# A change to a kernel

A Trainium2 kernel in raw Bass for eight cores. Each change is traced through the code before it is run; then its result is given, and at the end why.

## The inputs

From the reference program:

~~~python
D_MODEL = 2048
BATCH = 2
SEQ = 4096
DEPTH = 1
DEC_BATCH = 4
DEC_SEQ = 2048
MIX_WIDTH = D_MODEL
ATTN_WIDTH = MIX_WIDTH // 2
FOURIER_WIDTH = MIX_WIDTH - ATTN_WIDTH
HEAD_DIM = 128
N_HEADS = ATTN_WIDTH // HEAD_DIM
N_FOURIER_GROUPS = 4
FOURIER_GROUP_DIM = FOURIER_WIDTH // N_FOURIER_GROUPS
ROPE_THETA = 500000.0
ROPE_DIM = HEAD_DIM // 4
DILATED_PATTERNS = ((128, 1), (512, 4), (2048, 16))
QUERY_BLOCK = 128
RMS_EPS = 1e-6
IN_WIDTH = 4 * ATTN_WIDTH + 2 * FOURIER_WIDTH
def setup_inputs(seed: int = 0) -> dict:
    key = jax.random.key(seed)
    ks = jax.random.split(key, 8)
    nrm = jax.random.normal
    f32 = jnp.float32
    return {
        'x_prompt': nrm(ks[0], (BATCH, SEQ, D_MODEL), f32),
        'x_sample': nrm(ks[1], (DEC_BATCH, DEC_SEQ, D_MODEL), f32),
        'rms_gain': 1.0 + 0.02 * nrm(ks[2], (DEPTH, D_MODEL), f32),
        'w_in': nrm(ks[3], (DEPTH, D_MODEL, IN_WIDTH), f32) * (D_MODEL ** -0.5),
        'q_norm_gain': 1.0 + 0.02 * nrm(ks[4], (DEPTH, HEAD_DIM), f32),
        'k_norm_gain': 1.0 + 0.02 * nrm(ks[5], (DEPTH, HEAD_DIM), f32),
        'w_fourier': nrm(ks[6], (DEPTH, N_FOURIER_GROUPS, FOURIER_GROUP_DIM, FOURIER_GROUP_DIM), f32) * (FOURIER_GROUP_DIM ** -0.5),
        'w_out': nrm(ks[7], (DEPTH, MIX_WIDTH, D_MODEL), f32) * (MIX_WIDTH ** -0.5),
    }
~~~

## The kernel

This version passes the check below. Parts that the changes do not touch are left out, as marked.

~~~python
import math
from contextlib import ExitStack
import numpy as np
import ml_dtypes
import concourse.bass as bass
import concourse.mybir as mybir
from concourse.bass_utils import run_bass_kernel_spmd
F32 = mybir.dt.float32
BF16 = mybir.dt.bfloat16
AF = mybir.ActivationFunctionType
ALU = mybir.AluOpType
NT = 2048
DM = 2048
EPS = 1e-6
ATT_SCALE = 128 ** -0.5
BF = ml_dtypes.bfloat16
NXQ = 6
NW = 5
NA = 4
NS = 3
NO = 5
NP = 4
NX = 4
# ... lines 24 to 39 stand in the diff
        self.kind, self.idx, _ = UNITS[unit]
        self.where, self.b = where, b
        self.own = where == "own"
        self.sub = sub
        self.head = 2 * self.idx + sub
# ... lines 45 to 55 stand in the diff
    for n, it in enumerate(items):
        it.n = n
        it.first = it.unit not in seen
        seen.add(it.unit)
        if it.kind == "u" and it.own:
            n_dve += 1
            it.freed = ("dve", n_dve)
        else:
            it.ot = n_ot % NO
            n_ot += 1
            it.ot_before = ot_stores[it.ot]
            ot_stores[it.ot] += 2 if (it.kind in "kv" and not it.own) else 1
            if it.qk:
                it.q = n_qk
                n_qk += 1
                n_dve += 1
                it.freed = ("dve", n_dve)
            else:
                n_act += 1
                it.freed = ("act", n_act)
# ... lines 76 to 84 stand in the diff
    if it.own and it.sub == 0 and it.b == 3:
        if it.kind == "u" and it.idx >= 1:
            return it.idx - 1
        if it.kind == "gf" and it.idx == 2:
            return 3
    return None
def last_item(unit):
    return max(it.n for it in ITEMS if it.unit == unit)
def last_of_block(block):
    return max(it.n for it in ITEMS if it.where == "oth" and BLOCK0["oth"] + it.b == block)
VBASE = {1: 0, 4: 17, 16: 37}
N_BLOCKS = 24
N_GROUPS = 12
MASK_ROW = "LLLLabRRRRLabababR"
def score_blocks():
# ... lines 100 to 102 left out
    for g, (d, residues, j0) in enumerate(groups):
        nq = 16 // d
        for parity in range(2):
            pieces, kinds = [], ""
            for n, r in enumerate(residues):
                js = range(j0, j0 + 4) if d < 16 else [0]
                for i in range(nq + 1):
# ... lines 110 to 115 left out
                    pieces.append(dict(d=d, first_key=r + d * t0, q0=q0, c0=c0, ncol=128 * len(mine),
                                       v=VBASE[d] + r * (nq + 1) + i))
                    kinds += "".join("L" if i == 0 else "R" if i == nq else "b" if j == i else "a" for j in mine)
            blocks.append(dict(group=g, d=d, r=residues[0], parity=parity, pieces=pieces,
# ... lines 120 to 129 left out
SLICES = [(1, 2, 16, 16), (1025, 2, 16, 16), (0, 4, 0, 8), (2, 4, 8, 8)]
NG = 4
def build(debug=False):
    nc = bass.Bass("TRN2", target_bir_lowering=False)
    def D(name, shape, dt, kind="ExternalInput"):
        return nc.dram_tensor(name, shape, dt, kind=kind).ap()
    x_own = D("x_own", [NT, DM], F32)
    x_t = D("x_t", [N_XB, 4, 128, 2048], F32)
# ... lines 138 to 147 left out
    rope_d = D("rope", [2, 32, 1024 + NT], F32)
    masks_d = D("masks", [128, 128 * len(MASK_ROW)], BF16)
    dft_d = D("dft", [128, 48, 512], BF16)
    csm_d = D("csm", [128, 4, 2, 256], BF16)
    sgn_d = D("sgn", [128, 4], F32)
    y = D("y", [NT, DM], F32, kind="ExternalOutput")
    KS = D("KS", [8, 128, 4096], BF16, kind="Internal")
    VS = D("VS", [8, 128, 4096], BF16, kind="Internal")
    QS = D("QS", [8, 128, NT], BF16, kind="Internal")
    GAS = D("GAS", [8, 128, NT], BF16, kind="Internal")
    GFS = D("GFS", [8, 128, NT], BF16, kind="Internal")
    UOS = D("UOS", [8, 128, NT], BF16, kind="Internal")
    US = D("US", [32, 128, 1024], BF16, kind="Internal")
    with ExitStack() as st:
        sem = lambda name: st.enter_context(nc.semaphore(name))
        def SB(stack, name, shape, dt):
            return stack.enter_context(nc.sbuf_tensor("sb_" + name, shape, dt))
        def PS(stack, name, shape, dt):
            return stack.enter_context(nc.psum_tensor("ps_" + name, shape, dt))
        def SBn(stack, name, n, shape, dt):
            return [SB(stack, "%s%d" % (name, i), shape, dt) for i in range(n)]
        def PSn(stack, name, n, shape, dt):
            return [PS(stack, "%s%d" % (name, i), shape, dt) for i in range(n)]
        ident = SB(st, "ident", [128, 128], BF16)
        ones = SB(st, "ones", [128, 128], BF16)
        pswap = SB(st, "pswap", [128, 128], BF16)
        qg_t = SB(st, "qg_t", [128, 1], F32)
        kg_t = SB(st, "kg_t", [128, 1], F32)
        sgn = SB(st, "sgn", [128, 4], F32)
        with ExitStack() as sA:
            hTa = SB(sA, "hTa", [128, 16, NT], BF16)
            wbf = SBn(sA, "wbf", NW, [128, 16, 256], BF16)
            ot = SBn(sA, "ot", NO, [128, 512], BF16)
            with ExitStack() as s2:
                hTb = SB(s2, "hTb", [128, 16, 1024], BF16)
                with ExitStack() as s3:
                    xq = SBn(s3, "xq", NXQ, [128, 4, 512], F32)
                    sqb = SBn(s3, "sqb", 2, [128, 2, 512], F32)
                    xacc = SBn(s3, "xacc", 2, [128, 512], F32)
                    onesf = SB(s3, "onesf", [128, 128], F32)
                    g16 = SB(s3, "g16", [128, 16], F32)
                    rstd = SBn(s3, "rstd", 2, [128, 512], F32)
                with ExitStack() as s3:
                    cosT = SB(s3, "cosT", [32, 1024 + NT], F32)
                    sinT = SB(s3, "sinT", [32, 1024 + NT], F32)
                    sq = SBn(s3, "sq", NS, [128, 512], BF16)
                    rs = SBn(s3, "rs", NS, [128, 512], F32)
                    t1 = SBn(s3, "t1_", NS, [32, 512], F32)
                    t2 = SBn(s3, "t2_", NS, [32, 512], F32)
            with ExitStack() as s2:
                with ExitStack() as s3:
                    csm = SB(s3, "csm", [128, 4, 2, 256], BF16)
                    wfb = SB(s3, "wfb", [128, 4, 2, 256], BF16)
                    us = SB(s3, "us", [128, NT + 4], F32)
                    uo = SBn(s3, "uo", 2, [128, NT], BF16)
                    ud = SB(s3, "ud", [128, NT + 4], F32)
                    fp = SB(s3, "fp", [128, 1028], F32)
                    p0 = SB(s3, "p0", [128, 1], F32)
                    fg = SBn(s3, "fg", 2, [128, 4096], BF16)
                    fx = SBn(s3, "fx", 2, [128, 2, 128], BF16)
                    ug = SBn(s3, "ug", NG, [128, 2, 256], BF16)
                    Gm = SB(s3, "Gm", [128, 4, 4, 2, 256], BF16)
            with ExitStack() as s2:
                pacc = PSn(s2, "pacc", NA, [128, 512], F32)
                pss = PSn(s2, "pss", 2, [128, 512], F32)
                ppq = PSn(s2, "ppq", 2, [128, 512], F32)
                pg = [pss[0], pss[1], ppq[0], ppq[1]]
        with ExitStack() as sM:
# ... lines 216 to 228 stand in the diff
                mk = SB(s2, "mk", [128, 128 * len(MASK_ROW)], BF16)
                psc = PSn(s2, "psc", 2, [128, 512], F32)
                pnum = PSn(s2, "pnum", 2, [128, 512], F32)
# ... lines 232 to 242 stand in the diff
                    yo = SBn(s2, "yo", NX, [128, 512], F32)
                    py = PSn(s2, "py", 4, [128, 512], F32)
        d_c = sem("d_c")
        d_xq = [sem("d_xq%d" % i) for i in range(NXQ)]
        d_w = [sem("d_w%d" % i) for i in range(NW)]
        d_rope = sem("d_rope")
        d_uo = [sem("d_uo%d" % i) for i in range(2)]
        d_ot = [sem("d_ot%d" % i) for i in range(NO)]
        d_ug = [sem("d_ug%d" % i) for i in range(NG)]
        d_mk = sem("d_mk")
        d_hv = [sem("d_hv%d" % i) for i in range(2)]
        d_hk = [sem("d_hk%d" % i) for i in range(2)]
        d_hq = [sem("d_hq%d" % i) for i in range(2)]
        d_ga = sem("d_ga")
        d_TB = [sem("d_TB%d" % i) for i in range(2)]
        d_ur = [sem("d_ur%d" % i) for i in range(4)]
# ... lines 259 to 271 left out
        s_acc = sem("s_acc")
# ... lines 273 to 289 left out
        s_pv = sem("s_pv")
# ... lines 291 to 317 left out
        def tokens(it):
            return norm_dest(BLOCK0[it.where] + it.b)
        def sp_load_x(h, block, quarter):
            n = 4 * block + quarter
            if n >= NXQ:
                h.wait_ge(s_h, n - NXQ + 1)
            h.dma_start(out=xq[n % NXQ][:], in_=x_t[block, quarter].rearrange("p (c t) -> p c t", c=4)
                        ).then_inc(d_xq[n % NXQ], 16)
# ... lines 326 to 329 left out
        def sp_store_group(h, g):
            for k in range(16):
                n = 16 * g + k
                h.wait_ge(s_ug, n + 1)
                h.dma_start(out=US[2 * k:2 * k + 2, :, 256 * g:256 * g + 256].rearrange("t p c -> p t c"),
                            in_=ug[n % NG][:]).then_inc(d_ug[n % NG], 16)
        def sp_store_block(h, it):
            tsl = slice(512 * it.b, 512 * it.b + 512)
            if it.qk:
# ... lines 339 to 344 left out
            elif it.kind == "ga":
                h.dma_start(out=GAS[it.head, :, tsl], in_=src).then_inc(d_ot[it.ot], 16)
            elif it.kind == "gf":
                h.dma_start(out=GFS[it.head, :, tsl], in_=src).then_inc(d_ot[it.ot], 16)
            elif it.kind == "u":
                h.dma_start(out=UOS[it.head, :, tsl], in_=src).then_inc(d_ot[it.ot], 16)
            else:
                T = KS if it.kind == "k" else VS
                if it.own:
                    at = 1024 + 512 * it.b
                    h.dma_start(out=T[it.head, :, at:at + 512], in_=src).then_inc(d_ot[it.ot], 16)
                else:
                    h.dma_start(out=T[it.head, :, tsl], in_=src).then_inc(d_ot[it.ot], 16)
                    at = 3072 + 512 * it.b
# ... lines 359 to 377 stand in the diff
                    it = ITEMS[n]
                    if it.own and it.kind == "u" and it.b == 0:
                        if it.head == 0:
                            sp_load_uo(h, 0)
                        if it.head + 1 < 8:
                            sp_load_uo(h, it.head + 1)
                    if not it.qk and not (it.own and it.kind == "u"):
                        sp_store_block(h, it)
                    g = group_after(it)
                    if g is not None:
                        sp_store_group(h, g)
                if n >= 2 and ITEMS[n - 2].qk:
                    sp_store_block(h, ITEMS[n - 2])
        def sp_load_head(h, hd):
            sl = hd % 2
            if hd >= 2:
                h.wait_ge(s_vt, N_VT * (hd - 1))
                h.wait_ge(s_sc, N_BLOCKS * (hd - 1))
                h.wait_ge(s_q16, hd - 1)
            h.dma_start(out=vT[sl][:], in_=VS[hd]).then_inc(d_hv[sl], 16)
            h.dma_start(out=kT[sl][:], in_=KS[hd]).then_inc(d_hk[sl], 16)
            h.dma_start(out=qT[sl][:], in_=QS[hd]).then_inc(d_hq[sl], 16)
        def sp_load_TB(h, i):
            first, step, tile, n = SLICES[i]
            if i >= 2:
                h.wait_ge(s_po, 8 * (i - 1))
            at = {16: 16 * i, 8: 16 * i - 8 * (i - 2)}[n]
# ... lines 405 to 411 stand in the diff
            h.dma_start(out=ident[:], in_=ident_d).then_inc(d_c, 16)
            h.dma_start(out=ones[:], in_=ones_d).then_inc(d_c, 16)
            h.dma_start(out=pswap[:], in_=pswap_d).then_inc(d_c, 16)
            h.dma_start(out=qg_t[:], in_=qg).then_inc(d_c, 16)
            h.dma_start(out=kg_t[:], in_=kg).then_inc(d_c, 16)
# ... lines 417 to 422 stand in the diff
            h.wait_ge(s_acc, len(ITEMS))
            h.wait_ge(s_rot, N_QK)
            h.wait_ge(s_evD, N_EV["dve"])
            h.wait_ge(s_evA, N_EV["act"])
            for o in range(NO):
                h.wait_ge(d_ot[o], 16 * OT_STORES[o])
            for k in range(NG):
                h.wait_ge(d_ug[k], 16 * 64 // NG)
            h.wait_ge(s_fq, 8)
            h.dma_start(out=mk[:], in_=masks_d).then_inc(d_mk, 16)
            sp_load_head(h, 0)
            h.dma_start(out=gaT[:], in_=GAS[0]).then_inc(d_ga, 16)
            for hd in range(8):
                if hd + 1 < 8:
# ... lines 437 to 450 stand in the diff
            sp_load_TB(h, 2)
            sp_load_TB(h, 3)
            h.wait_ge(s_mixF, 32)
            for n in range(64 + 1):
                if n < 64:
                    g, t = n // 16, n % 16
                    if n >= NX:
                        h.wait_ge(s_yo, n - NX + 1)
                    h.dma_start(out=xr[n % NX][:],
                                in_=x_own[128 * t:128 * t + 128, 512 * g:512 * g + 512]).then_inc(d_xr[n % NX], 16)
                if n >= 1:
                    g, t = (n - 1) // 16, (n - 1) % 16
                    h.wait_ge(s_yo, n)
# ... lines 464 to 467 left out
        def pool_load_unit(h, u):
            if u >= NW:
                h.wait_ge(s_acc, last_item(u - NW) + 1)
            kind, i, _ = UNITS[u]
            h.dma_start(out=wbf[u % NW][:], in_=w_in[W_COL[kind] + i].rearrange("p (c n) -> p c n", c=16)
                        ).then_inc(d_w[u % NW], 16)
        def pool_x_sum(h, m):
            block, k = m // 8, m % 8
            if k == 0:
                return
            h.wait_ge(s_xh, m + 1)
            if k >= 2:
                h.wait_ge(s_xa, 7 * block + k - 1)
            h.tensor_tensor(out=xacc[block % 2][:], in0=xacc[block % 2][:], in1=sqb[m % 2][:, 0, :],
                            op=ALU.add).then_inc(s_xa, 1)
        def pool_rotate(h, it):
            p = it.q % NS
            at = 512 * it.b + (1024 if it.own else 0)
            tsl = slice(at, at + 512)
            h.wait_ge(s_evD, it.freed[1])
            h.wait_ge(d_rope, 32)
            h.tensor_tensor(out=t1[p][:], in0=ot[it.ot][0:32, :], in1=cosT[:, tsl], op=ALU.mult).then_inc(s_t1, 1)
            h.wait_ge(s_t1, it.q + 1)
            h.wait_ge(s_t2, it.q + 1)
            h.tensor_tensor(out=ot[it.ot][0:32, :], in0=t1[p][:], in1=t2[p][:], op=ALU.add).then_inc(s_rot, 1)
        def pool_fold_odd(h, ct):
            f = fg[ct % 2]
            h.wait_ge(s_fs, ct + 1)
            if ct >= 2:
                h.wait_ge(s_g, 16 * (ct // 2))
            h.tensor_tensor(out=f[:, 2049:3072], in0=ud[:, 1:1024], in1=ud[:, 2047:1024:-1], op=ALU.add)
# ... lines 499 to 504 stand in the diff
                pool_load_unit(h, u)
            for m in range(8):
# ... lines 507 to 522 stand in the diff
                    h.memset(ud[:, NT:NT + 1], 0.0)
                    for ck in range(2):
                        h.memset(fg[ck][:, 512:513], 0.0)
                        h.memset(fx[ck][:], 0.0).then_inc(s_z, 1)
                if n >= 2 and ITEMS[n - 2].qk:
                    pool_rotate(h, ITEMS[n - 2])
                if n < len(ITEMS) and ITEMS[n].own and ITEMS[n].kind == "u" and ITEMS[n].b == 3:
                    pool_fold_odd(h, ITEMS[n].head)
            h.wait_ge(s_acc, len(ITEMS))
            h.wait_ge(s_evD, N_EV["dve"])
            h.wait_ge(s_evA, N_EV["act"])
            for o in range(NO):
                h.wait_ge(d_ot[o], 16 * OT_STORES[o])
            for k in range(NG):
                h.wait_ge(d_ug[k], 16 * 64 // NG)
            h.wait_ge(s_fq, 8)
            for hd in range(8 + 1):
                if hd < 8:
                    h.wait_ge(d_hq[hd % 2], 16 * (hd // 2 + 1))
                    if hd >= 1:
                        h.wait_ge(s_sc, N_BLOCKS * hd - 8)
                    h.tensor_copy(out=q4[:].rearrange("p (r m) -> p r m", r=4),
                                  in_=qT[hd % 2][:].rearrange("p (m r) -> p r m", r=4)).then_inc(s_q4, 1)
                    if hd >= 1:
                        h.wait_ge(s_sc, N_BLOCKS * hd)
                    h.tensor_copy(out=q16[:].rearrange("p (r m) -> p r m", r=16),
                                  in_=qT[hd % 2][:].rearrange("p (m r) -> p r m", r=16)).then_inc(s_q16, 1)
# ... lines 550 to 555 left out
            h.wait_ge(s_pv, 8 * N_BLOCKS)
            for g in range(4):
                if g == 2:
                    h.wait_ge(s_mixF, 32)
                wt = wo01 if g < 2 else wo23
# ... lines 561 to 565 left out
        def pe_x_sum(h, block):
            h.wait_ge(s_xa, 7 * block + 7)
            if block >= 2:
                h.wait_ge(s_xl, block - 1)
            h.matmul(pss[block % 2][:], lhsT=onesf[:], rhs=xacc[block % 2][:], start=True, stop=True).then_inc(s_sum, 1)
# ... lines 571 to 576 left out
        def pe_item(h, it):
            a = it.n % NA
            sl = it.unit % NW
            if it.first:
                h.wait_ge(d_w[sl], 16 * (it.unit // NW + 1))
# ... lines 582 to 584 left out
            block = BLOCK0[it.where] + it.b
            for c in range(16):
                if c % 4 == 0:
                    h.wait_ge(s_h, 4 * block + c // 4 + 1)
                m = h.matmul(pacc[a][:], lhsT=wbf[sl][:, c, 128 * it.sub:128 * it.sub + 128], rhs=src[:, c, :],
                             start=c == 0, stop=c == 15)
                if c == 15:
                    m.then_inc(s_acc, 1)
        def pe_maps(h):
# ... lines 594 to 597 left out
            for k, (g, s, ck) in enumerate(GM_PIECES):
                if k >= 4:
                    h.wait_ge(s_Gm, k - 3)
                for ek in range(2):
                    m = h.matmul(pg[k % 4][:, 0:256], lhsT=csm[:, s, ek, 128 * ck:128 * ck + 128],
                                 rhs=wfb[:, g, ek, :], start=ek == 0, stop=ek == 1)
                    if ek == 1:
                        m.then_inc(s_gm, 1)
        def pe_group(h, g):
# ... lines 607 to 610 left out
            for k in range(16):
# ... lines 612 to 614 left out
                for half in range(2):
                    tile = 2 * k + half
                    parts = [(fg[ck][:, 128 * tile:128 * tile + 128], ROW_SET[tile], ck) for ck in range(2)]
                    if tile in PADDED:
                        parts += [(fx[ck][:, PADDED[tile], :], 0, ck) for ck in range(2)]
                    for j, (rows, s, ck) in enumerate(parts):
                        m = h.matmul(pg[n % 4][:, 256 * half:256 * half + 256], lhsT=rows, rhs=Gm[:, g, s, ck, :],
                                     start=j == 0, stop=j == len(parts) - 1)
                m.then_inc(s_g, 1)
        def pe_proj(h):
            pe_x_sum(h, 0)
            for n in range(len(ITEMS) + 2):
                if n < len(ITEMS):
                    it = ITEMS[n]
# ... lines 629 to 636 stand in the diff
                if n >= 1 and n - 1 < len(ITEMS) and ITEMS[n - 1].qk:
                    q = ITEMS[n - 1].q
                    h.wait_ge(s_sq, q + 1)
                    if q >= 2:
                        h.wait_ge(s_ln, q - 1)
                    else:
                        h.wait_ge(s_xl, N_XB)
                    h.matmul(pss[q % 2][:], lhsT=ones[:], rhs=sq[q % NS][:], start=True, stop=True).then_inc(s_pss, 1)
                if n >= 2 and ITEMS[n - 2].qk:
                    it = ITEMS[n - 2]
                    q = it.q
                    h.wait_ge(s_evD, it.freed[1])
                    if q >= 2:
                        h.wait_ge(s_t2, q - 1)
                    h.matmul(ppq[q % 2][:], lhsT=pswap[:], rhs=ot[it.ot][:], start=True, stop=True).then_inc(s_ppq, 1)
        def pe_vtrans(h, hd, g):
# ... lines 653 to 662 left out
            for j, (vi, k0, d) in enumerate(VT_GROUPS[g]):
                m = h.transpose(out=pvt[n % 2][:, j, :], in_=vT[sl][:, k0:k0 + 127 * d + 1:d], identity=ident[:])
                if j == len(VT_GROUPS[g]) - 1:
                    m.then_inc(s_vt, 1)
        def pe_scores(h, hd, b):
            sl = hd % 2
            n = N_BLOCKS * hd + b
# ... lines 670 to 679 left out
            q = {1: qT[sl], 4: q4, 16: q16}[block["d"]]
            h.matmul(psc[n % 2][:], lhsT=ident[:], rhs=mk[:, block["mask"]:block["mask"] + 512], start=True, stop=False)
            for k, p in enumerate(block["pieces"]):
                d, k0, q0, c0, ncol = p["d"], p["first_key"], p["q0"], p["c0"], p["ncol"]
                last = k == len(block["pieces"]) - 1
                m = h.matmul(psc[n % 2][:, c0:c0 + ncol], lhsT=kT[sl][:, k0:k0 + 127 * d + 1:d],
# ... lines 686 to 698 left out
        def pe_values(h, hd, b):
            n = N_BLOCKS * hd + b
# ... lines 701 to 708 left out
            for k, p in enumerate(block["pieces"]):
                cols = slice(p["c0"], p["c0"] + p["ncol"])
                h.matmul(pnum[bank][:, cols], lhsT=Vd[hd % 2][:, p["v"], :], rhs=PT[n % NP][:, cols],
                         start=not odd and k == 0, stop=odd and k == len(block["pieces"]) - 1)
            h.matmul(pden[bank][:], lhsT=ones[:], rhs=PT[n % NP][:], start=not odd, stop=odd).then_inc(s_pv, 1)
        def pe_program(h):
            h.wait_ge(d_c, 128)
            pe_proj(h)
            h.wait_ge(d_mk, 16)
            for g in range(N_VT):
                pe_vtrans(h, 0, g)
            for n in range(8 * N_BLOCKS + 2):
                if n < 8 * N_BLOCKS:
                    hd, b = n // N_BLOCKS, n % N_BLOCKS
                    pe_scores(h, hd, b)
                    if hd + 1 < 8 and b in VT_AFTER:
                        pe_vtrans(h, hd + 1, VT_AFTER[b])
                if n >= 2:
                    pe_values(h, (n - 2) // N_BLOCKS, (n - 2) % N_BLOCKS)
            h.wait_ge(s_aN, 8 * N_GROUPS)
# ... lines 729 to 734 stand in the diff
                        h.wait_ge(s_mixF, n - 7)
                    for k in range(k_tiles):
                        if e == 0 and i == 0 and k % 8 == 0:
# ... lines 738 to 744 stand in the diff
            h.wait_ge(s_mixF, 32)
            for n in range(64):
                g, t = n // 16, n % 16
                wt = wo01 if g < 2 else wo23
                l0 = 512 * (g % 2)
                if t == 0:
                    h.wait_ge(d_wo[g], 32)
                if n >= 4:
                    h.wait_ge(s_yo, n - 3)
                for c in range(16):
                    m = h.matmul(py[n % 4][:], lhsT=mixT[:, c, 128 * t:128 * t + 128], rhs=wt[:, c, l0:l0 + 512],
                                 start=c == 0, stop=c == 15)
                    if c == 15:
                        m.then_inc(s_py, 1)
        def act_x_square(h, m):
            n = m // 2
            h.wait_ge(d_xq[n % NXQ], 16 * (n // NXQ + 1))
            if m >= 2:
                block, k = (m - 2) // 8, (m - 2) % 8
                if k == 0:
                    h.wait_ge(s_xh, m - 1)
                else:
                    h.wait_ge(s_xa, 7 * block + k)
            h.activation(out=sqb[m % 2][:], in_=xq[n % NXQ][:, 2 * (m % 2):2 * (m % 2) + 2, :],
                         func=AF.Square).then_inc(s_xs, 1)
        def act_x_root(h, block):
            h.wait_ge(s_sum, block + 1)
            if block >= 2:
                h.wait_ge(s_h, 4 * (block - 1))
            h.activation(out=rstd[block % 2][:], in_=pss[block % 2][:], func=AF.Ln, scale=1.0 / DM,
                         bias=EPS).then_inc(s_xl, 1)
            h.wait_ge(s_xl, block + 1)
            h.activation(out=rstd[block % 2][:], in_=rstd[block % 2][:], func=AF.Exp, scale=-0.5).then_inc(s_xr, 1)
        def act_group(h, g):
            for k in range(16):
                n = 16 * g + k
                h.wait_ge(s_g, n + 1)
                if n >= NG:
                    h.wait_ge(d_ug[n % NG], 16 * (n // NG))
                h.copy(out=ug[n % NG][:], in_=pg[n % 4][:].rearrange("p (t c) -> p t c", t=2)).then_inc(s_ug, 1)
        def act_proj(h):
            for m in range(8):
                act_x_square(h, m)
            act_x_root(h, 0)
            for n in range(len(ITEMS) + 1):
# ... lines 790 to 798 stand in the diff
                        for k, (g, s, ck) in enumerate(GM_PIECES):
                            h.wait_ge(s_gm, k + 1)
                            h.copy(out=Gm[:, g, s, ck, :], in_=pg[k % 4][:, 0:256]).then_inc(s_Gm, 1)
                    h.wait_ge(s_acc, n + 1)
                    if it.qk:
                        if it.q >= NS:
                            h.wait_ge(s_pss, it.q - NS + 1)
                        h.activation(out=sq[it.q % NS][:], in_=pacc[a][:], func=AF.Square).then_inc(s_sq, 1)
                    elif not (it.own and it.kind == "u"):
                        if it.ot_before:
                            h.wait_ge(d_ot[it.ot], 16 * it.ot_before)
                        if it.kind in "vu":
# ... lines 811 to 818 stand in the diff
                if n >= 1 and ITEMS[n - 1].qk:
                    q = ITEMS[n - 1].q
                    h.wait_ge(s_pss, q + 1)
                    if q >= NS:
                        h.wait_ge(s_evD, QK_FREED[q - NS])
                    h.activation(out=rs[q % NS][:], in_=pss[q % 2][:], func=AF.Ln, scale=1.0 / 128,
                                 bias=EPS).then_inc(s_ln, 1)
                    h.wait_ge(s_ln, q + 1)
                    h.activation(out=rs[q % NS][:], in_=rs[q % NS][:], func=AF.Exp, scale=-0.5).then_inc(s_rs, 1)
        def act_vd(h, hd, g):
            n = N_VT * hd + g
            h.wait_ge(s_vt, n + 1)
            if hd >= 2:
                h.wait_ge(s_pv, N_BLOCKS * (hd - 1))
            k = len(VT_GROUPS[g])
            h.copy(out=Vd[hd % 2][:, 8 * g:8 * g + k, :], in_=pvt[n % 2][:, 0:k, :]).then_inc(s_vdA, 1)
        def act_program(h):
# ... lines 836 to 838 left out
            for n in range(8 * N_BLOCKS + 5):
                hd, b = n // N_BLOCKS, n % N_BLOCKS
                if n < 8 * N_BLOCKS:
                    h.wait_ge(s_sc, n + 1)
                    if n >= NP:
                        h.wait_ge(s_pv, n - NP + 1)
                    h.activation(out=PT[n % NP][:], in_=psc[n % 2][:], func=AF.Exp, scale=ATT_SCALE).then_inc(s_pt, 1)
                    if hd + 1 < 8 and VT_AFTER.get(b, 1) % 2 == 0:
                        act_vd(h, hd + 1, VT_AFTER[b])
                if 2 <= n < 8 * N_BLOCKS + 2:
                    hd, b = (n - 2) // N_BLOCKS, (n - 2) % N_BLOCKS
                    block = BLOCKS[b]
                    if block["d"] == 1 and block["parity"] == 1:
                        group = block["group"]
                        h.wait_ge(s_pv, N_BLOCKS * hd + b + 1)
# ... lines 854 to 857 left out
                if n >= N_BLOCKS + 4 and (n - 4) % N_BLOCKS == 0:
                    hd = (n - 4) // N_BLOCKS - 1
# ... lines 860 to 863 left out
        def dve_x_pair(h, m):
            block, k = m // 8, m % 8
            h.wait_ge(s_xs, m + 1)
            if k == 0 and block >= 2:
                h.wait_ge(s_sum, block - 1)
            out = xacc[block % 2][:] if k == 0 else sqb[m % 2][:, 0, :]
            h.tensor_tensor(out=out, in0=sqb[m % 2][:, 0, :], in1=sqb[m % 2][:, 1, :], op=ALU.add).then_inc(s_xh, 1)
        def dve_x_norm(h, block):
            h.wait_ge(s_xr, block + 1)
            if block >= 6:
                h.wait_ge(s_acc, last_of_block(block - 2) + 1)
            to = norm_dest(block)
            for c in range(16):
                n = 4 * block + c // 4
                if c % 4 == 0:
                    h.wait_ge(d_xq[n % NXQ], 16 * (n // NXQ + 1))
                m = h.scalar_tensor_tensor(out=to[:, c, :], in0=xq[n % NXQ][:, c % 4, :], scalar=g16[:, c:c + 1],
                                           in1=rstd[block % 2][:], op0=ALU.mult, op1=ALU.mult)
                if c % 4 == 3:
                    m.then_inc(s_h, 1)
        def dve_fold(h, it):
            ct, blk = it.head, slice(512 * it.b, 512 * it.b + 512)
            h.wait_ge(s_acc, it.n + 1)
# ... lines 887 to 918 left out
            h.tensor_tensor(out=f[:, 513:1024], in0=us[:, 2047:1536:-1], in1=us[:, 1025:1536], op=ALU.subtract)
            h.scalar_tensor_tensor(out=f[:, 1537:2048], in0=us[:, 1025:1536], scalar=minus_e,
                                   in1=us[:, 2047:1536:-1], op0=ALU.mult, op1=ALU.add)
            h.tensor_scalar(out=f[:, 1536:1537], in0=us[:, 1536:1537], scalar1=own_half, scalar2=None, op0=ALU.mult)
            h.tensor_copy(out=x[:, 0, 0:1], in_=fp[:, 512:513])
            h.tensor_scalar(out=x[:, 1, 0:1], in0=fp[:, 512:513], scalar1=other_half, scalar2=None,
                            op0=ALU.mult).then_inc(s_fe, 1)
            h.wait_ge(s_p0, 2 * ct + 1)
            h.scalar_tensor_tensor(out=f[:, 2048:2049], in0=ud[:, 0:1], scalar=other_half, in1=p0[:],
                                   op0=ALU.mult, op1=ALU.add).then_inc(s_p0, 1)
        def dve_proj(h):
            for m in range(8):
                dve_x_pair(h, m)
# ... lines 932 to 942 stand in the diff
                    it = ITEMS[n - 1]
                    h.wait_ge(s_rs, it.q + 1)
                    if it.ot_before:
                        h.wait_ge(d_ot[it.ot], 16 * it.ot_before)
                    h.scalar_tensor_tensor(out=ot[it.ot][:], in0=pacc[it.n % NA][:],
                                           scalar=(qg_t if it.kind == "q" else kg_t)[:], in1=rs[it.q % NS][:],
                                           op0=ALU.mult, op1=ALU.mult).then_inc(s_evD, 1)
                if n >= 2 and ITEMS[n - 2].qk:
                    it = ITEMS[n - 2]
                    at = 512 * it.b + (1024 if it.own else 0)
                    tsl = slice(at, at + 512)
                    h.wait_ge(s_ppq, it.q + 1)
                    h.wait_ge(d_rope, 32)
# ... lines 956 to 959 left out
        def dve_vd(h, hd, g):
            n = N_VT * hd + g
            h.wait_ge(s_vt, n + 1)
            if hd >= 2:
                h.wait_ge(s_pv, N_BLOCKS * (hd - 1))
            h.tensor_copy(out=Vd[hd % 2][:, 8 * g:8 * g + 8, :], in_=pvt[n % 2][:, 0:8, :]).then_inc(s_vdD, 1)
        def dve_group(h, hd, b):
# ... lines 967 to 969 left out
            h.wait_ge(s_pv, N_BLOCKS * hd + b + 1)
# ... lines 971 to 992 left out
        def dve_program(h):
# ... lines 994 to 996 left out
            for n in range(8 * N_BLOCKS + 6):
                hd, b = n // N_BLOCKS, n % N_BLOCKS
                if hd + 1 < 8 and VT_AFTER.get(b, 0) % 2 == 1:
                    dve_vd(h, hd + 1, VT_AFTER[b])
                if 2 <= n < 8 * N_BLOCKS + 2 and BLOCKS[(n - 2) % N_BLOCKS]["parity"] == 1:
                    dve_group(h, (n - 2) // N_BLOCKS, (n - 2) % N_BLOCKS)
                if n >= N_BLOCKS + 5 and (n - 5) % N_BLOCKS == 0:
                    hd = (n - 5) // N_BLOCKS - 1
# ... lines 1005 to 1009 left out
            for i, (col, step, tile, k_tiles) in enumerate(SLICES):
                for e in range(8):
                    n = 8 * i + e
                    h.wait_ge(s_po, n + 1)
                    mix = mixT[:, 8 + e, col:min(col + 512 * step, NT):step]
                    h.tensor_tensor(out=mix, in0=po[n % 8][:], in1=mix, op=ALU.mult).then_inc(s_mixF, 1)
# ... lines 1016 to 1028 left out
def _blocks_by_feature(x):
    x = x.reshape(N_XB, 512, 4, 4, 128).transpose(0, 2, 4, 3, 1)
    return np.ascontiguousarray(x).reshape(N_XB, 4, 128, 2048)
# ... lines 1032 to 1040 left out
def _dft_tables(kind):
    N = 2048 if kind == "S" else 4096
    first = 2048 if kind == "B" else 0
# ... lines 1044 to 1047 left out
    for col, step, tile, k_tiles in SLICES:
        k = first + col + step * np.arange(512, dtype=np.int64)
# ... lines 1050 to 1059 left out
        out.append(np.concatenate([a, b]).reshape(k_tiles, 128, 512))
    return np.ascontiguousarray(np.concatenate(out).transpose(1, 0, 2)).astype(BF)
def _csm_table(kind):
    S = 2048 if kind == "S" else 4096
# ... lines 1064 to 1071 left out
def _sgn_table(kind):
    e = 1.0 if kind == "S" else -1.0
    own = 0.0 if kind == "S" else 1.0
    return np.tile(np.array([[e, -e, own, 1.0 - own]], dtype=np.float32), (128, 1))
# ... lines 1076 to 1091 left out
def _consts(kind):
    if kind not in _CONST_CACHE:
        _CONST_CACHE[kind] = dict(dft=_dft_tables(kind), csm=_csm_table(kind), masks=_masks(kind),
                                  sgn=_sgn_table(kind))
    return _CONST_CACHE[kind]
def make_in_maps(x_prompt, x_sample, rms_gain, w_in, q_norm_gain, k_norm_gain, w_fourier, w_out):
# ... lines 1098 to 1113 left out
    zeros = np.zeros((NT, DM), dtype=np.float32)
    in_maps = []
    for c in range(8):
        if c < 4:
# ... lines 1118 to 1123 left out
            pos_own = 2048 * half + np.arange(NT)
            pos_halo = h0 + np.arange(1024)
        else:
# ... lines 1127 to 1129 left out
            pos_own = np.arange(NT)
# ... lines 1131 to 1133 left out
        m.update(
            x_own=np.ascontiguousarray(xo), x_t=_blocks_by_feature(np.concatenate([xo, xt, xh], axis=0)),
            rope=_rope_tables(np.concatenate([pos_halo, pos_own])),
            masks=cst["masks"], dft=cst["dft"], csm=cst["csm"], sgn=cst["sgn"],
        )
        in_maps.append(m)
# ... lines 1140 to 1151 left out
~~~

## The check

Each version is built for the chip and then run in the instruction-level simulator with its race detector on. The run must end, and the outputs must be finite and agree with the reference within bounds. A version can fail by a data race, a semaphore race, a deadlock, NaN or inf, wrong values, a read of memory that it has not written, or a refusal by the build. The simulator fills memory that was never written with NaN and refuses most reads of bytes that still belong to an earlier tile.

## Change 1, to the kernel above

~~~diff
--- before.py
+++ after.py
@@ -24,16 +24,23 @@
 N_XB = 10
 BLOCK0 = {"own": 0, "oth": 4, "halo": 8}
 UNITS = ([("v", i, ("own",)) for i in range(4)]
+         + [("ga", i, ("own",)) for i in range(4)]
          + [("u", i, ("oth",)) for i in range(4)]
-         + [("ga", i, ("own",)) for i in range(4)]
+         + [("gf", i, ("own",)) for i in range(2)]
+         + [("q", i, ("own",)) for i in range(4)]
          + [("k", i, ("halo", "own")) for i in range(4)]
          + [("v", i, ("halo",)) for i in range(4)]
-         + [("q", i, ("own",)) for i in range(4)]
-         + [("gf", i, ("own",)) for i in range(2)]
          + [("u", i, ("own",)) for i in range(4)]
          + [("gf", i, ("own",)) for i in range(2, 4)])
 W_COL = {"q": 0, "k": 4, "v": 8, "ga": 12, "u": 16, "gf": 20}
 N_TOKEN_BLOCKS = {"own": 4, "oth": 4, "halo": 2}
+X_FROM = {1: 0, 2: 8, 3: 16, 4: 34, 5: 46, 6: 66, 7: 74, 8: 96, 9: 104}
+X_SQUARES = {X_FROM[b] + i: 8 * b + 2 * i for b in X_FROM for i in range(4)}
+X_ROOT = {X_FROM[b] + 4: b for b in X_FROM}
+X_LOADS = {0: [(1, 2), (1, 3), (2, 0), (2, 1)], 8: [(2, 2), (2, 3), (3, 0), (3, 1)],
+           16: [(3, 2), (3, 3), (4, 0), (4, 1)], 24: [(4, 2), (4, 3), (5, 0), (5, 1)], 40: [(5, 2), (5, 3)],
+           42: [(6, 0), (6, 1)], 54: [(6, 2), (6, 3)], 56: [(7, 0), (7, 1)], 76: [(7, 2), (7, 3)],
+           78: [(8, 0), (8, 1)], 84: [(8, 2), (8, 3)], 86: [(9, 0), (9, 1)], 103: [(9, 2), (9, 3)]}
 class Item:
     def __init__(self, unit, sub, where, b):
         self.unit = unit
@@ -45,11 +52,13 @@
         self.qk = self.kind in ("q", "k")
 def make_items():
     items = []
-    for first in (0, 4):
-        items += [Item(u, sub, UNITS[u][2][0], b) for b in range(4) for u in range(first, first + 4) for sub in range(2)]
-    for u in range(8, len(UNITS)):
-        items += [Item(u, sub, where, b) for sub in range(2) for where in UNITS[u][2]
-                  for b in range(N_TOKEN_BLOCKS[where])]
+    for u, (kind, i, wheres) in enumerate(UNITS):
+        if u < 4 or wheres == ("oth",):
+            if i == 0:
+                items += [Item(u + j, sub, wheres[0], b) for b in range(4) for j in range(4) for sub in range(2)]
+        else:
+            items += [Item(u, sub, where, b) for sub in range(2) for where in wheres
+                      for b in range(N_TOKEN_BLOCKS[where])]
     n_act = n_dve = n_qk = n_ot = 0
     ot_stores = [0] * NO
     seen = set()
@@ -76,9 +85,8 @@
     return items, ot_stores, {"act": n_act, "dve": n_dve}
 ITEMS, OT_STORES, N_EV = make_items()
 N_QK = sum(it.qk for it in ITEMS)
-N_STREAM = 8 * (N_XB - 1)
 FIRST_QK = min(it.n for it in ITEMS if it.qk)
-FIRST_GF = min(it.n for it in ITEMS if it.kind == "gf")
+AFTER_QK = max(it.n for it in ITEMS if it.qk) + 5
 FIRST_U_OWN = min(it.n for it in ITEMS if it.kind == "u" and it.own)
 QK_FREED = [it.freed[1] for it in ITEMS if it.qk]
 def group_after(it):
@@ -216,13 +224,15 @@
             mixT = SB(sM, "mixT", [128, 16, NT], BF16)
             TB0 = SB(sM, "TB0", [128, 16, 512], BF16)
             with ExitStack() as s2:
-                qT = SBn(s2, "qT", 2, [128, NT], BF16)
-                kT = SBn(s2, "kT", 2, [128, 4096], BF16)
-                vT = SBn(s2, "vT", 2, [128, 4096], BF16)
+                qT, kT, vT, Vd = [], [], [], []
+                for i in range(2):
+                    qT.append(SB(s2, "qT%d" % i, [128, NT], BF16))
+                    kT.append(SB(s2, "kT%d" % i, [128, 4096], BF16))
+                    vT.append(SB(s2, "vT%d" % i, [128, 4096], BF16))
+                    Vd.append(SB(s2, "Vd%d" % i, [128, 69, 128], BF16))
                 gaT = SB(s2, "gaT", [128, NT], BF16)
                 q4 = SB(s2, "q4", [128, NT], BF16)
                 q16 = SB(s2, "q16", [128, NT], BF16)
-                Vd = SBn(s2, "Vd", 2, [128, 69, 128], BF16)
                 PT = SBn(s2, "PT", NP, [128, 512], BF16)
                 accN = SBn(s2, "accN", 2, [128, NT], F32)
                 accD = SBn(s2, "accD", 2, [128, NT], F32)
@@ -232,11 +242,15 @@
                 pden = PSn(s2, "pden", 2, [128, 512], F32)
                 pvt = PSn(s2, "pvt", 2, [128, 8, 128], BF16)
             with ExitStack() as sCD:
-                wo01 = SB(sCD, "wo01", [128, 16, 1024], BF16)
                 with ExitStack() as s2:
-                    ur = SB(s2, "ur", [128, 32, 1024], BF16)
+                    urO = SB(s2, "urO", [128, 16, 1024], BF16)
+                    urE = SB(s2, "urE", [128, 16, 1024], BF16)
+                    po = PSn(s2, "po", 8, [128, 512], F32)
+                with ExitStack() as s2:
+                    SB(s2, "over_urO", [128, 16, 1024], BF16)
+                    SB(s2, "over_urE", [128, 16, 1024], BF16)
                     TB = [TB0, SB(s2, "TB1", [128, 16, 512], BF16)]
-                    po = PSn(s2, "po", 8, [128, 512], F32)
+                    wo01 = SB(s2, "wo01", [128, 16, 1024], BF16)
                 with ExitStack() as s2:
                     wo23 = SB(s2, "wo23", [128, 16, 1024], BF16)
                     xr = SBn(s2, "xr", NX, [128, 512], F32)
@@ -359,19 +373,13 @@
                     h.dma_start(out=T[it.head, :, at:at + 512], in_=src).then_inc(d_ot[it.ot], 16)
         def sp_proj(h):
             for n in range(len(ITEMS) + 2):
-                if n < N_STREAM - 8 and n % 8 == 0:
-                    sp_load_x(h, n // 8 + 1, 2)
-                    sp_load_x(h, n // 8 + 1, 3)
-                    sp_load_x(h, n // 8 + 2, 0)
-                    sp_load_x(h, n // 8 + 2, 1)
-                if n == N_STREAM - 8:
-                    sp_load_x(h, N_XB - 1, 2)
-                    sp_load_x(h, N_XB - 1, 3)
+                for block, quarter in X_LOADS.get(n, []):
+                    sp_load_x(h, block, quarter)
                 if n == FIRST_QK:
                     h.wait_ge(s_h, 4 * N_XB)
                     h.dma_start(out=cosT[:], in_=rope_d[0]).then_inc(d_rope, 16)
                     h.dma_start(out=sinT[:], in_=rope_d[1]).then_inc(d_rope, 16)
-                if n == FIRST_GF + 4:
+                if n == AFTER_QK:
                     h.wait_ge(s_rot, N_QK)
                     h.dma_start(out=csm[:], in_=csm_d).then_inc(d_csm, 16)
                 if n < len(ITEMS):
@@ -405,7 +413,8 @@
             h.dma_start(out=TB[i % 2][:, 0:n, :], in_=dft_d[:, at:at + n, :]).then_inc(d_TB[i % 2], 16)
         def sp_load_ur(h, q):
             at = (16 + 8 * q) % 32
-            h.dma_start(out=ur[:, at:at + 8, :], in_=US[at:at + 8].rearrange("t p c -> p t c")).then_inc(d_ur[q], 16)
+            to = (urO if q < 2 else urE)[:, at % 16:at % 16 + 8, :]
+            h.dma_start(out=to, in_=US[at:at + 8].rearrange("t p c -> p t c")).then_inc(d_ur[q], 16)
         def sp_program(h):
             for quarter in range(4):
                 sp_load_x(h, 0, quarter)
@@ -417,6 +426,7 @@
             h.dma_start(out=sgn[:], in_=sgn_d).then_inc(d_c, 16)
             h.dma_start(out=onesf[:], in_=onesf_d).then_inc(d_c, 16)
             h.dma_start(out=g16[:], in_=rms_g).then_inc(d_c, 16)
+            h.wait_ge(d_w[0], 16)
             sp_load_x(h, 1, 0)
             sp_load_x(h, 1, 1)
             sp_proj(h)
@@ -437,14 +447,15 @@
                     sp_load_head(h, hd + 1)
                 if hd == 7:
                     sp_load_TB(h, 0)
+                    h.wait_ge(s_pv, 7 * N_BLOCKS)
+                    sp_load_ur(h, 0)
+                    sp_load_ur(h, 1)
                     h.dma_start(out=mixT[:, 8:16, :], in_=GFS.rearrange("c p k -> p c k")).then_inc(d_mf, 16)
                 if hd >= 1:
                     h.wait_ge(s_mixA, hd)
                     h.dma_start(out=gaT[:], in_=GAS[hd]).then_inc(d_ga, 16)
             h.wait_ge(s_mixA, 8)
             h.wait_ge(s_pv, 8 * N_BLOCKS)
-            sp_load_ur(h, 0)
-            sp_load_ur(h, 1)
             sp_load_TB(h, 1)
             sp_load_ur(h, 2)
             sp_load_ur(h, 3)
@@ -499,6 +510,7 @@
             h.tensor_tensor(out=f[:, 3072:4096], in0=ud[:, 0:1024], in1=ud[:, 2048:1024:-1],
                             op=ALU.subtract).then_inc(s_fq, 1)
         def pool_program(h):
+            h.wait_ge(d_xq[2], 16)
             pool_load_unit(h, 0)
             h.wait_ge(d_xq[3], 16)
             for u in range(1, 4):
@@ -507,16 +519,16 @@
                 pool_x_sum(h, m)
             loaded = 4
             for n in range(len(ITEMS) + 2):
-                if n < N_STREAM and n % 8 < 4:
-                    pool_x_sum(h, 8 * (n // 8 + 1) + 2 * (n % 8))
-                    pool_x_sum(h, 8 * (n // 8 + 1) + 2 * (n % 8) + 1)
-                if n == 4:
+                if n in X_SQUARES:
+                    pool_x_sum(h, X_SQUARES[n])
+                    pool_x_sum(h, X_SQUARES[n] + 1)
+                if n == 12:
                     pool_load_unit(h, loaded)
                     loaded += 1
                 if n < len(ITEMS) and n == last_item(ITEMS[n].unit) and loaded < len(UNITS):
                     pool_load_unit(h, loaded)
                     loaded += 1
-                if n == FIRST_GF + 4:
+                if n == AFTER_QK:
                     h.wait_ge(s_rot, N_QK)
                     h.dma_start(out=wfb[:], in_=w_f.rearrange("g (c p) e -> p g c e", p=128)).then_inc(d_wf, 16)
                     h.memset(us[:, NT:NT + 1], 0.0)
@@ -629,8 +641,8 @@
                     if n == FIRST_U_OWN:
                         pe_maps(h)
                     pe_item(h, it)
-                    if n < N_STREAM and n % 8 == 4:
-                        pe_x_sum(h, n // 8 + 1)
+                    if n in X_ROOT:
+                        pe_x_sum(h, X_ROOT[n])
                     g = group_after(it)
                     if g is not None:
                         pe_group(h, g)
@@ -729,6 +741,7 @@
             h.wait_ge(s_aD, 8 * 8)
             for i, (col, step, tile, k_tiles) in enumerate(SLICES):
                 h.wait_ge(d_TB[i % 2], 16 * (i // 2 + 1))
+                rows = urO if tile == 16 else urE
                 for e in range(8):
                     n = 8 * i + e
                     if n >= 8:
@@ -738,7 +751,7 @@
                             h.wait_ge(d_ur[k // 8], 16)
                         if e == 0 and i >= 2 and k == 0:
                             h.wait_ge(d_ur[i], 16)
-                        m = h.matmul(po[n % 8][:], lhsT=ur[:, tile + k, 128 * e:128 * e + 128], rhs=TB[i % 2][:, k, :],
+                        m = h.matmul(po[n % 8][:], lhsT=rows[:, (tile + k) % 16, 128 * e:128 * e + 128], rhs=TB[i % 2][:, k, :],
                                      start=k == 0, stop=k == k_tiles - 1)
                         if k == k_tiles - 1:
                             m.then_inc(s_po, 1)
@@ -790,9 +803,9 @@
                 if n < len(ITEMS):
                     it = ITEMS[n]
                     a = n % NA
-                    if n < N_STREAM and n % 8 < 4:
-                        act_x_square(h, 8 * (n // 8 + 1) + 2 * (n % 8))
-                        act_x_square(h, 8 * (n // 8 + 1) + 2 * (n % 8) + 1)
+                    if n in X_SQUARES:
+                        act_x_square(h, X_SQUARES[n])
+                        act_x_square(h, X_SQUARES[n] + 1)
                     if n == FIRST_QK:
                         h.wait_ge(s_h, 4 * N_XB)
                     if n == FIRST_U_OWN:
@@ -811,8 +824,8 @@
                             h.copy(out=ot[it.ot][:], in_=pacc[a][:]).then_inc(s_evA, 1)
                         else:
                             h.activation(out=ot[it.ot][:], in_=pacc[a][:], func=AF.Silu).then_inc(s_evA, 1)
-                    if n < N_STREAM and n % 8 == 4:
-                        act_x_root(h, n // 8 + 1)
+                    if n in X_ROOT:
+                        act_x_root(h, X_ROOT[n])
                     g = group_after(it)
                     if g is not None:
                         act_group(h, g)
@@ -932,11 +945,11 @@
             h.wait_ge(d_c, 128)
             dve_x_norm(h, 0)
             for n in range(len(ITEMS) + 2):
-                if n < N_STREAM and n % 8 < 4:
-                    dve_x_pair(h, 8 * (n // 8 + 1) + 2 * (n % 8))
-                    dve_x_pair(h, 8 * (n // 8 + 1) + 2 * (n % 8) + 1)
-                if n < N_STREAM and n % 8 == 4:
-                    dve_x_norm(h, n // 8 + 1)
+                if n in X_SQUARES:
+                    dve_x_pair(h, X_SQUARES[n])
+                    dve_x_pair(h, X_SQUARES[n] + 1)
+                if n in X_ROOT:
+                    dve_x_norm(h, X_ROOT[n])
                 if n < len(ITEMS) and ITEMS[n].own and ITEMS[n].kind == "u":
                     dve_fold(h, ITEMS[n])
                 if n >= 1 and n - 1 < len(ITEMS) and ITEMS[n - 1].qk:
~~~

### Trace

1. Hunks in order.
- UNITS reordered: v own, ga, u oth, gf 0–1, q, k, v halo, u own, gf 2–3. Hand tables X_FROM, X_SQUARES, X_ROOT and X_LOADS replace the regular x streaming through `xq`, `sqb`, `xacc`, `rstd`, `pss`.
- make_items: block-major for units 0–3 and for u oth.
- N_STREAM and FIRST_GF go; AFTER_QK appears.
- sM: `qT/kT/vT/Vd` grouped by slot; `ur` split into `urO` and `urE`; `wo01` moved behind TB1.
- SP: X_LOADS; csm load at AFTER_QK; `sp_load_ur` targets; a `d_w[0]` wait; ur loads 0 and 1 moved into head 7.
- Pool: a `d_xq[2]` wait; x sums by table; unit 4 loaded at n == 12; wfb load and the memsets at AFTER_QK.
- PE, ACT, DVE: table lookups; `rows` in the Fourier matmul.

2. Item numbers. v own 0–31 (block b at 8b..8b+7), ga 32–63, u oth 64–95 (b0 64–71, b1 72–79, b2 80–87, b3 88–95), gf 96–111, q 112–143, k 144–191 (12 per unit), v halo 192–207 (4 per unit), u own 208–239, gf 240–255. N_QK = 32 + 48 = 80, FIRST_QK = 112, FIRST_U_OWN = 208, AFTER_QK = 191 + 5 = 196.

3. x loads against slots. `if n >= NXQ: h.wait_ge(s_h, n - NXQ + 1)` with NXQ = 6.
- First trip: SP 0 loads quarters 6..9, waiting for s_h 1..4, which block 0's norm gives.
- Middle: SP 40 loads 22, 23, waiting for s_h 17, 18 (block 4, norm at item 38). SP 76 loads 30, 31, waiting for 25, 26 (block 6, norm at item 70).
- Last: SP 103 loads 38, 39, waiting for 33, 34 (block 8, norm at item 100).

The list runs 6..39 with no gap. Does a square need a quarter that SP has not reached? ACT at item 76 squares (7,2), which SP loads at iteration 76, after storing only items up to 75. That closes.

4. Norm into hTb. `if block >= 6: h.wait_ge(s_acc, last_of_block(block - 2) + 1)`. Block 6 at DVE 70 waits for s_acc 72, which PE item 71 gives. Does item 71 need that norm? It reads block 4 (s_h 20), and an ACT-freed pacc bank, so there is no cycle. Block 7 at 78 waits for 80, and item 79 reads block 5. Blocks 8 and 9 wait for 88 and 96, long reached or reachable by PE. Item 80 needs block 6, normed at 70. The two hTb slots are thus reused correctly here.

5. Weights. Unit 4 loads at n = 12, before its first use at 32. Unit 5 loads at n = 25 (last item of unit 0) and waits for s_acc 26. Unit 8 loads at 31, when unit 3 ends. Unit 12 loads at 63, when unit 7 ends. SP's `h.wait_ge(d_w[0], 16)` follows x quarters 0..3, and Pool's `d_xq[2]` wait needs only those. No cycle.

6. cosT over xq. `h.wait_ge(s_h, 4 * N_XB)` at 112 asks for 40, which block 9's norm at DVE 108 gives, before 112. ACT has the same wait before writing `sq`. The PE line `h.wait_ge(s_xl, N_XB)` guards pss for q < 2. Closed.

7. What lies under csm? `hTa`, `wbf` and `ot` stay on sA. The first s2 then puts `hTb` (16·1024·2 = 32768 bytes) directly after `ot`, and closes. The second s2 opens with `csm` at the same address: csm 4096, wfb 4096, us 2052·4 = 8208, uo 8192, ud 8208. These cover hTb's 32768 bytes entirely. csm takes hTb columns c = 0 and 1 (2048 bytes each), wfb takes c = 2 and 3. Reuse is also forced by size: the first region reaches about 206 KiB, so the second cannot sit beside it.

8. Who still reads hTb when csm is loaded? SP at n == 196: `h.wait_ge(s_rot, N_QK)` then `h.dma_start(out=csm[:], in_=csm_d)`. s_rot = 80 follows items up to 191. SP has also stored items up to 195, so their matmuls are done. Items 196–207 are v halo, units 23–25. norm_dest is not printed, but own blocks fill hTa's 2048 tokens and the block - 2 wait in step 4 puts blocks 4 to 9 in hTb. Each of these items runs `for c in range(16)` with `rhs=src[:, c, :]` on blocks 8 and 9, c = 0 included.

Before the change v halo preceded q, so s_rot = N_QK lay past every hTb read. The new order takes that away, and no s_acc wait for item 207 replaces it.

9. Can anything order it by another route? PE item 196 and later wait for weights, s_h and a pacc bank, none of which waits for d_csm. SP waits for nothing from PE beyond item 195. Pool at n == 196 waits only for s_rot before the wfb DMA, and then memsets `us[:, NT:NT + 1]` and `ud`. So DMA writes and most of these PE reads of the same bytes are unordered on every schedule. Where the write lands first, V of the halo for later heads is computed from the csm table. The Trainium skill's DMA engine page says the ordering an author has is a completion semaphore; none is waited on here by the halo matmuls.

10. Remaining places. urO takes bytes 0..32767 after TB0; slot 0 (qT0, kT0, vT0, Vd0) takes 4096 + 8192 + 8192 + 17664 = 38144. Only slot 0 is covered, last used by head 6, and `h.wait_ge(s_pv, 7 * N_BLOCKS)` precedes the load. urE, TB1 and the second loads follow s_pv = 192. `(tile + k) % 16` indexes are 0..15 for tile 16 and 0..7, 8..15 for tiles 0 and 8: consistent.

11. wo01 now spans bytes 81920..114688 of that region, over q4, q16, PT and accN (92672..109056). Pool's printed guard is `s_pv` 8·24 = 192, while accN of head 7 is still used after the last value matmul. Lines 550–555 of Pool are left out, so whether this is ordered cannot be settled.

12. Weighing. Step 8 is certain on every schedule and met in the projection phase, long before step 11's open question. The race detector should report the csm write against the halo matmuls' reads of hTb. Wrong V values, or a refused read of another tensor's bytes, would be the other faces of the same fault. The forecast is a data race.

Verdict before the run: it fails with a data race (chance of passing: 4 in 100).

### Result

The version read memory that it had not written, or went out of bounds.

~~~text
RuntimeError: Attempt to read data for sbuf tensor sb_hTb (id: 23) accessed memory that's potentially conflicting with
  - sb_csm (line 172, 
~~~

## Trying a fix

Step 8 found this: `sb_csm`, loaded at `AFTER_QK` = 196, overlies `sb_hTb`, which items 196–207 still read. The message is cut after line 172. Both loads and the Pool memsets need `s_acc` = 208. Step 11's `wo01` also gets an `s_mixA` guard.

~~~diff
--- before.py
+++ after.py
@@ -87,5 +87,5 @@
 N_QK = sum(it.qk for it in ITEMS)
 FIRST_QK = min(it.n for it in ITEMS if it.qk)
-AFTER_QK = max(it.n for it in ITEMS if it.qk) + 5
+AFTER_QK = max(it.n for it in ITEMS if it.qk or it.where != "own") + 1
 FIRST_U_OWN = min(it.n for it in ITEMS if it.kind == "u" and it.own)
 QK_FREED = [it.freed[1] for it in ITEMS if it.qk]
@@ -382,4 +382,5 @@
                 if n == AFTER_QK:
                     h.wait_ge(s_rot, N_QK)
+                    h.wait_ge(s_acc, AFTER_QK)
                     h.dma_start(out=csm[:], in_=csm_d).then_inc(d_csm, 16)
                 if n < len(ITEMS):
@@ -531,4 +532,5 @@
                 if n == AFTER_QK:
                     h.wait_ge(s_rot, N_QK)
+                    h.wait_ge(s_acc, AFTER_QK)
                     h.dma_start(out=wfb[:], in_=w_f.rearrange("g (c p) e -> p g c e", p=128)).then_inc(d_wf, 16)
                     h.memset(us[:, NT:NT + 1], 0.0)
@@ -567,4 +569,5 @@
             h.wait_ge(s_mixA, 8)
             h.wait_ge(s_pv, 8 * N_BLOCKS)
+            h.wait_ge(s_mixA, 8)
             for g in range(4):
                 if g == 2:
~~~

`AFTER_QK` becomes 208, so SP has stored item 207 before it waits for `s_acc` 208, and neither wait needs `pe_maps`, which starts only at item 208. No cycle appears. The `s_mixA` wait reuses a count that SP already awaits; it likely covers the last uses of `accN` and `accD`. The main risk is a second fault in the attention or Fourier phase, which the first run never reached, since several guards there are left out. Chance of passing: 80 in 100.

The patched version passed the check.

The pass confirms that moving `AFTER_QK` to 208, together with the `s_acc` waits, cures the overlap (not run on a chip). It gives up overlapping both table loads with items 196–207. "the Pool memsets need `s_acc` = 208" is too wide: only that of `us` (byte 16384) lies in `hTb`; that of `ud` starts at 32800. Pool's new `s_acc` wait repeats unit 30's. The added `s_mixA` wait changes nothing: the first context line of its hunk, left out of the printed kernel, shows that Pool already waits for the same count just before `s_pv`.

## Why change 1 failed

The check refuses most reads of bytes that belong to another tile by then; a reused address needs a wait or a barrier that covers the old tile's last reader when that reader is on another engine than the new tile's writer, as here. Before the change, halo work preceded q, so the one wait for the rotations also covered the last read of `hTb`. A chip would be harmed too (not run): the matmuls could take bytes of the `csm` table as tokens.

The trace in hindsight. Steps 7 to 9 reached the true pair. Step 12 went wrong: "The race detector should report the csm write against the halo matmuls' reads of hTb", with the refused read listed only as another face of the fault. Which check speaks first was assumed. One load faced twelve items of 16 matmuls each, so reads after the write were to be expected, and such a read stops the run by itself.

Step 9 closes on a completion semaphore that the halo matmuls do not wait for, but they must read before the load writes, so the missing wait is the one step 8 names. Step 9 also mentions the `us` memset without placing it: 4096 + 4096 + 8192 = 16384, inside `hTb` at c = 8, so it was a further conflict.

Step 11's list omits `accD`, which begins at 109056, under `wo01`'s end at 114688. Its question was open on the lines then printed. The context of the last hunk of the patch shows that Pool waited for `s_mixA` 8 before the `wo01` loads all along, so the added wait was not needed. That this count covers the last uses of `accN` and `accD` rests on lines that are left out.

To carry over. When a work order is permuted, recheck each wait that guarded a reused address: does the last reader still precede the event waited for? If reads of the old tile can follow the new tile's write, this simulator may refuse the read, as here, instead of reporting a data race.
